# A change to a kernel

A Trainium2 kernel in Tile for eight cores. Each change is traced through the code before it is run; then its result is given, and at the end why.

## The inputs

From the reference program:

~~~python
D_MODEL = 1024
BATCH = 1
SEQ = 1024
DEPTH = 1
MIX_WIDTH = D_MODEL
POOL_CH = D_MODEL // 4
POOL_GROUPS = 4
POOL_GROUP_DIM = POOL_CH // POOL_GROUPS
POOL_WINDOWS = (2, 4, 8, 16)
CONV_CH = D_MODEL // 4
DW_CONV_LEN = 31
MEM_TOKENS = 256
MEM_HEADS = 4
MEM_CH = D_MODEL // 2
MEM_HEAD_DIM = MEM_CH // MEM_HEADS
IN_PROJ_WIDTH = POOL_CH + 2 * CONV_CH + MEM_CH
N_EXPERTS = 64
TOP_K = 8
EXPERT_DIM = D_MODEL // 4
SHARED_DIM = D_MODEL // 4
ROUTED_SCALE = 2.5
MOE_BLOCK = 128
LN_EPS = 1e-5
DEEPNORM_ALPHA = float((2 * DEPTH) ** 0.25)
DEEPNORM_BETA = float((8 * DEPTH) ** -0.25)
kernel_name = "hymba_pool_conformer_memattn_moe_deepnorm"
_drawn_inputs = setup_float32
def setup_float32(seed: int = 0) -> dict:
    key = jax.random.key(0)
    ks = jax.random.split(key, 26)
    f32 = jnp.float32
    nrm = lambda k, shape, scale: jax.random.normal(k, shape, f32) * scale
    L = DEPTH
    return {
        "x": nrm(ks[0], (BATCH, SEQ, D_MODEL), 1.0),
        "mem": nrm(ks[1], (BATCH, MEM_TOKENS, D_MODEL), 1.0),
        "w_in": nrm(ks[2], (L, D_MODEL, IN_PROJ_WIDTH), D_MODEL ** -0.5),
        "w_pool": nrm(ks[3], (L, POOL_GROUPS, POOL_GROUP_DIM, POOL_GROUP_DIM), POOL_GROUP_DIM ** -0.5),
        "pool_scale": 1.0 + nrm(ks[4], (L, POOL_CH), 0.02),
        "w_dw": nrm(ks[5], (L, DW_CONV_LEN, CONV_CH), DW_CONV_LEN ** -0.5),
        "b_dw": nrm(ks[6], (L, CONV_CH), 0.02),
        "conv_norm_g": 1.0 + nrm(ks[7], (L, CONV_CH), 0.02),
        "conv_norm_b": nrm(ks[8], (L, CONV_CH), 0.02),
        "w_kv": nrm(ks[9], (L, D_MODEL, 2 * MEM_CH), D_MODEL ** -0.5),
        "w_out": nrm(ks[10], (L, MIX_WIDTH, D_MODEL), MIX_WIDTH ** -0.5 * DEEPNORM_BETA),
        "ln1_g": 1.0 + nrm(ks[11], (L, D_MODEL), 0.02),
        "ln1_b": nrm(ks[12], (L, D_MODEL), 0.02),
        "w_router": nrm(ks[13], (L, D_MODEL, N_EXPERTS), D_MODEL ** -0.5),
        "router_bias": nrm(ks[14], (L, N_EXPERTS), 0.01),
        "w_gate": nrm(ks[15], (L, N_EXPERTS, D_MODEL, EXPERT_DIM), D_MODEL ** -0.5),
        "w_up": nrm(ks[16], (L, N_EXPERTS, D_MODEL, EXPERT_DIM), D_MODEL ** -0.5),
        "w_down": nrm(ks[17], (L, N_EXPERTS, EXPERT_DIM, D_MODEL), EXPERT_DIM ** -0.5 * DEEPNORM_BETA),
        "w_gate_sh": nrm(ks[18], (L, D_MODEL, SHARED_DIM), D_MODEL ** -0.5),
        "w_up_sh": nrm(ks[19], (L, D_MODEL, SHARED_DIM), D_MODEL ** -0.5),
        "w_down_sh": nrm(ks[20], (L, SHARED_DIM, D_MODEL), SHARED_DIM ** -0.5 * DEEPNORM_BETA),
        "ln2_g": 1.0 + nrm(ks[21], (L, D_MODEL), 0.02),
        "ln2_b": nrm(ks[22], (L, D_MODEL), 0.02),
        "mem_norm_g": 1.0 + nrm(ks[23], (D_MODEL,), 0.02),
        "mem_norm_b": nrm(ks[24], (D_MODEL,), 0.02),
    }
def setup_float32(seed=0):
    import zlib
    import numpy as np
    out = dict(_drawn_inputs(seed))
    spreads = {}
    factors = {'pool_scale': 10.256,
     'b_dw': 3.132,
     'conv_norm_g': 12.042,
     'conv_norm_b': 11.91,
     'ln2_g': 20.662,
     'ln2_b': 21.341,
     'mem_norm_g': 8.0,
     'mem_norm_b': 10.68}
    for name, (base, spread) in spreads.items():
        noise = np.random.default_rng([zlib.crc32(name.encode()), seed]).standard_normal(out[name].shape)
        drawn = base * np.exp(spread * noise) if base else spread * noise
        out[name] = __import__('jax').numpy.asarray(drawn.astype(out[name].dtype))
    for name, factor in factors.items():
        out[name] = (out[name] * factor).astype(out[name].dtype)
    return out
def setup_inputs():
    return {k: jnp.asarray(v).astype(jnp.bfloat16) for k, v in setup_float32(0).items()}
~~~

## The kernel

This version passes the check below. Parts that the changes do not touch are left out, as marked.

~~~python
import numpy as np
import ml_dtypes
import concourse.bass as bass
from concourse import mybir
from concourse.libnrt import PhysicalAddress, get_dma_mask_from_physical, logical_to_physical_core_id
F32 = mybir.dt.float32
F16 = mybir.dt.float16
BF = mybir.dt.bfloat16
U32 = mybir.dt.uint32
I32 = mybir.dt.int32
ALU = mybir.AluOpType
ACTF = mybir.ActivationFunctionType
AX = mybir.AxisListType
ALL8 = ("core_a", "core_b", "hbm")
GROUPS = [list(range(8))]
ALPHA = float(2 ** 0.25)
EPS = 1e-5
CAP = 128
NX = 8
NL = 2
NP = 8 + NX + NL
def input_shard_spec():
    return {"w_kv": (None, None, ALL8)}
def _consts():
    c16 = np.zeros((128, 736), np.float16)
    c16[:, 0:128] = np.eye(128)
    c16[:, 128:256] = np.arange(CAP)[None, :] + 1
    c16[:, 320:448] = CAP
    c16[0:64, 448:512] = np.triu(np.ones((64, 64)), 1)
    c16[0:64, 512] = np.arange(64)
    c16[:, 513] = 1.0
    c16[:, 520:528] = np.arange(8)[None, :] * 128 + np.arange(128)[:, None] + 1
    c16[:, 528:535] = (np.arange(7)[None, :] + 1) * CAP
    c16[:, 544:672] = np.triu(np.ones((128, 128)))
    e = np.arange(64)
    c16[0:64, 515] = e % 8
    c16[0:64, 672:736] = (e[:, None] // 8 == e[None, :] // 8) & (e[:, None] < e[None, :])
    p16 = np.zeros((8, 128, 1032), np.float16)
    p32 = np.zeros((8, 128, 16), np.float32)
    for c in range(8):
        t0 = 128 * c
        for g, w in enumerate((2, 4, 8, 16)):
            lo = w // 2
            hi = w - 1 - lo
            for t in range(128):
                a, b = max(t0 + t - lo, 0), min(t0 + t + hi + 1, 1024)
                for s in range(a, b):
                    v = 1.0 / (b - a) - (1.0 if s == t0 + t else 0.0)
                    r = s - t0
                    if 0 <= r < 128:
                        p16[c, r, g * 128 + t] = v
                    elif r < 0:
                        p16[c, r + 16, 520 + g * 128 + t] = v
                    else:
                        p16[c, r - 128 + 16, 520 + g * 128 + t] = v
        for j in range(8):
            p16[c, 8 * c + j, 512 + j] = 1.0
        p32[c, 0:64, 12] = e // 8 == c
        p32[c, :, 10] = 0.0 if c == 0 else 1.0
        p32[c, :, 11] = 0.0 if c == 7 else 1.0
        p32[c, :, 1:9] = 8 * np.arange(8)[None, :] + c
        p32[c, :, 9] = 1024 + np.arange(128) + 1
# ... lines 63 to 66 left out
def kernel(tc, ins, outs):
# ... lines 68 to 70 left out
    V, S, G, T, SP = nc.vector, nc.scalar, nc.gpsimd, nc.tensor, nc.sync
# ... lines 72 to 79 left out
    with ExitStack() as es:
        dram = es.enter_context(tc.tile_pool(name="dram", bufs=1, space=bass.MemoryType.DRAM))
# ... lines 82 to 86 left out
        def PT(shape, dt=F16):
            return pt.tile(shape, dt, name="t", tag="t")
        def PM(shape, dt=F32):
            return pm.tile(shape, dt, name="m", tag="m")
        def PA(shape, dt=F32):
            return pa.tile(shape, dt, name="a", tag="a")
        def keep(n, cols=512):
            w = PM([128, 512])
            for _ in range(n):
                T.matmul(w[:, 0:cols], ibf, wd_s[:, 0, 0:cols], start=True, stop=True)
        xall = dram.tile([1024, 1024], F16, name="xall")
        part = dram.tile([1152, 1024], BF, name="part")
        aid = cp.tile([128, 2, 128], F16, name="aid")
        c16 = cp.tile([128, 736], F16, name="c16")
        cbf = cp.tile([128, 256], BF, name="cbf")
        p16 = cp.tile([128, 1032], F16, name="p16")
        own = cp.tile([64, 8], F16, name="own")
        p32 = cp.tile([128, 16], F32, name="p32")
        x1 = cp.tile([128, 1024], F16, name="x1")
        pw = cp.tile([128, 4], F32, name="pw")
        wg_e = wp.tile([128, 8, 8, 512], BF, name="wg_e")
        wd_e = wp.tile([128, 8, 2, 1024], BF, name="wd_e")
        wg_s = wp.tile([128, 8, 512], BF, name="wg_s")
        wd_s = wp.tile([128, 2, 1024], BF, name="wd_s")
        hTs = cp.tile([128, 2, 128], F16, name="hTs")
        ln2g = cp.tile([128, 1024], BF, name="ln2g")
        ln2b = cp.tile([128, 1024], BF, name="ln2b")
        ident = c16[:, 0:128]
        iota1 = c16[:, 128:256]
        ibf = cbf[:, 0:128]
        onesbf = cbf[:, 128:256]
        zero = wg_e[:, 4, 0:2, :].rearrange("p k c -> p (k c)")
        V.memset(zero[:], 0.0)
        V.memset(pw[:], -0.5)
        def rstd_of(dst, var_ap, n):
            G.tensor_tensor(dst, var_ap, pw[:, 0:n], ALU.pow)
        with tc.sbuf_pool(name="ap", bufs=1) as ap:
            win = ap.tile([128, 8, 1280], BF, name="win")
            diag = wg_e[:, 6:8].rearrange("p e k c -> p (e k c)")[:, 0:7936].rearrange("p (a k c) -> p a k c", a=2, k=31)
            vecs = ap.tile([2, 128], BF, name="vecs")
            vT = ap.tile([128, 2], BF, name="vT")
            kvg = wd_e[:, 6:8].rearrange("p e t c -> p (e t c)").bitcast(F16).rearrange("p (r f) -> p r f", r=8)
            kvs = ap.tile([128, 512], F16, name="kvs")
            mstk = ExitStack()
            m1 = mstk.enter_context(tc.sbuf_pool(name="m1", bufs=1))
            mem_sb = m1.tile([128, 2, 1024], BF, name="mem_sb")
            wkv = m1.tile([128, 8, 128], BF, name="wkv")
            x_sb = ap.tile([128, 1024], BF, name="x_sb")
            xh = ap.tile([32, 1024], BF, name="xh")
            wout = ap.tile([128, 8, 1024], BF, name="wout")
            wdw = ap.tile([31, 256], BF, name="wdw")
            bdw = ap.tile([1, 256], BF, name="bdw")
            cng = ap.tile([128, 256], BF, name="cng")
            cnb = ap.tile([128, 256], BF, name="cnb")
            wpl = ap.tile([128, 2, 128], BF, name="wpl")
            ln1g = ap.tile([128, 1024], BF, name="ln1g")
            ln1b = ap.tile([128, 1024], BF, name="ln1b")
            wr = ap.tile([128, 8, 64], BF, name="wr")
            rb = ap.tile([128, 64], BF, name="rb")
            V.memset(vecs[:], 0.0)
            rows = wg_e[0:1, 5, :, :].rearrange("p k c -> p (k c)").rearrange("p (i f) -> p i f", i=4)
            gbm = ap.tile([128, 2, 8], BF, name="gbm")
# ... lines 149 to 154 left out
            depth = [3]
            def paced(out_, in_, probe):
                if len(landed) >= depth[0]:
                    SP.reg_load(thr, landed[-depth[0]])
                SP.dma_start(out=out_, in_=in_)
                landed.append(probe.bitcast(I32))
            def load_expert(ev, wgt, wdt, which=(0, 1, 2), eng=None):
                for i in which:
                    dst = wdt if i == 2 else wgt[:, :, i * 256:(i + 1) * 256]
                    src = (wgd, wud, wdd)[i][:, bass.ds(ev, 1), :, :].rearrange("p o k c -> p (o k) c")
                    if eng is not None:
                        eng.dma_start(out=dst, in_=src)
                        landed.append(dst[0:1, 0, 0:2].bitcast(I32))
                        continue
                    for q in range(4):
                        if i == 2:
                            sl = (slice(None), slice(q // 2, q // 2 + 1), slice(512 * (q % 2), 512 * (q % 2) + 512))
                        else:
                            sl = (slice(None), slice(2 * q, 2 * q + 2), slice(None))
                        paced(dst[sl], src[sl], dst[sl][0:1, 0, 0:2])
            def zeros(i):
                n = 2 if i < 4 else 1
                SP.dma_start(out=part[256 * i:256 * i + 128 * n, :].rearrange("(a p) f -> p a f", p=128),
                             in_=zero[:].unsqueeze(1).to_broadcast([128, n, 1024]))
                pass
# ... lines 180 to 198 left out
            SP.dma_start(out=bdw[:], in_=ins["b_dw"][0:1, :])
            def load_wout(c):
                paced(wout[:, 2 * c:2 * c + 2, :], wout_v[:, 2 * c:2 * c + 2, :], wout[0:1, 2 * c, 0:2])
            def load_wpl(g):
                r0 = 64 * (g % 2)
                SP.dma_start(out=wpl[r0:r0 + 64, g // 2, r0:r0 + 64], in_=ins["w_pool"][0, g])
# ... lines 205 to 217 left out
            zeros(0)
            for i, nm in enumerate(("ln1_g", "ln1_b", "ln2_g", "ln2_b")):
                SP.dma_start(out=rows[:, i, :], in_=ins[nm][0:1, :])
                if i == 1:
# ... lines 222 to 233 left out
            ET = mybir.EngineType
            pe_order = ExitStack()
            pe_order.enter_context(tc.manual_schedule(engines={ET.PE}))
            memT = m1.tile([128, 8, 256], BF, name="memT")
            prod = m1.tile([128, 8, 128], F32, name="prod")
            gwh = m1.tile([128, 8, 128], F16, name="gwh")
            gwl = m1.tile([128, 8, 128], F16, name="gwl")
            for q in range(2):
                ps = PT([128, 4, 256], BF)
                for k in range(4):
                    for t in range(2):
                        T.transpose(ps[:, k, 128 * t:128 * t + 128],
                                    mem_sb[:, t, :].rearrange("p (d k) -> p k d", k=8)[:, 4 * q + k, :], ibf)
                S.copy(memT[:, 4 * q:4 * q + 4, :], ps[:])
            for q, E_ in enumerate((V, G)):
                qs = slice(4 * q, 4 * q + 4)
                E_.tensor_tensor(prod[:, qs, :], wkv[:, qs, :], gbm[:, 0, qs].unsqueeze(2).to_broadcast([128, 4, 128]), ALU.mult)
                E_.tensor_copy(gwh[:, qs, :], prod[:, qs, :])
                E_.tensor_tensor(gwl[:, qs, :], prod[:, qs, :], gwh[:, qs, :], ALU.subtract)
            stm = m1.tile([128, 2, 2, 6], F32, name="stm")
            mvm = m1.tile([128, 2, 4], F32, name="mvm")
            dgm = m1.tile([128, 4, 128], F32, name="dgm")
            onef = m1.tile([128, 128], F32, name="onef")
            idf = m1.tile([128, 128], F32, name="idf")
            G.tensor_copy(onef[:], onesbf)
            G.tensor_copy(idf[:], ibf)
            for t in range(2):
                for n in range(2):
# ... lines 262 to 269 left out
            for ct in range(2):
                T.transpose(wps[:, ct, 0:31], wdw[:, ct * 128:(ct + 1) * 128], ibf[0:31, 0:31])
            wdT = ap.tile([128, 2, 32], F32, name="wdT")
            V.tensor_scalar(wdT[:, :, 0:31], wps[:, :, 0:31], 0.5, None, ALU.mult)
            xT = ap.tile([128, 8, 160], BF, name="xT")
            xhT = ap.tile([128, 8, 32], BF, name="xhT")
            ps = PT([128, 8, 128], BF)
            for k in range(8):
                T.transpose(ps[:, k, :], x_sb[:, k * 128:(k + 1) * 128], ibf)
            S.copy(xT[:, :, 16:144], ps[:])
            cb = PM([128, 2])
            kvp = PM([128, 256])
            st = PA([128, 512])
            for k in range(8):
# ... lines 284 to 292 left out
            for i in range(4):
                T.matmul(st[:, i * 128:(i + 1) * 128], onef[:], dgm[:, i, :], start=True, stop=True)
            ps = PT([128, 8, 32], BF)
            for k in range(8):
                T.transpose(ps[:, k, :], xh[:, k * 128:(k + 1) * 128], ibf[0:32, 0:32])
            t0 = m1.tile([128, 256], F32, name="t0")
            t1 = prod[:, 0:2, :].rearrange("p a b -> p (a b)")
            cbs = ap.tile([128, 2], F32, name="cbs")
# ... lines 301 to 316 left out
            a2 = astk.enter_context(tc.sbuf_pool(name="a2", bufs=1, reuse_waits="tile"))
            def taps(ct):
                for k in range(31):
                    if k % 5 in (0, 2):
                        S.activation(diag[:, ct, k, :], ibf, ACTF.Copy, scale=wdT[:, ct, k:k + 1])
                    elif k % 10 == 4:
                        G.tensor_scalar(diag[:, ct, k, :], ibf, wdT[:, ct, k:k + 1], None, ALU.mult)
                    else:
                        V.tensor_scalar(diag[:, ct, k, :], ibf, wdT[:, ct, k:k + 1], None, ALU.mult)
            glu = ap.tile([128, 2, 160], F16, name="glu")
            for ct in range(2):
                va = PM([128, 160])
                vg = PM([128, 160])
                for k in range(8):
                    T.matmul(vg[:], win[:, k, 512 + ct * 128:640 + ct * 128], xT[:, k, :], start=(k == 0), stop=(k == 7))
                for k in range(8):
                    T.matmul(va[:], win[:, k, 256 + ct * 128:384 + ct * 128], xT[:, k, :], start=(k == 0), stop=(k == 7))
                th = ap.tile([128, 160], F32, name="th", tag="th", bufs=2)
# ... lines 335 to 337 left out
            taps(1)
            qps = PM([128, 4, 128])
            for h in range(4):
                for k in range(8):
                    T.matmul(qps[:, h, :], win[:, k, 768 + h * 128:896 + h * 128], xT[:, k, 16:144], start=(k == 0), stop=(k == 7))
            qh = ap.tile([128, 4, 128], F16, name="qh")
            ql = ap.tile([128, 4, 128], F16, name="ql")
            S.copy(qh[:], qps[:])
            V.tensor_tensor(ql[:], qps[:], qh[:], ALU.subtract)
            uo = ap.tile([128, 256], F16, name="uo")
            uh = ap.tile([32, 256], F16, name="uh")
            up = PM([128, 256])
            for k in range(8):
                T.matmul(up[:], xT[:, k, 16:144], win[:, k, 0:256], start=(k == 0), stop=(k == 7))
            S.copy(uo[:], up[:])
            up2 = PM([32, 256])
            for k in range(8):
                T.matmul(up2[:], xhT[:, k, :], win[:, k, 0:256], start=(k == 0), stop=(k == 7))
# ... lines 356 to 361 left out
            vps = PT([128, 2], BF)
            T.transpose(vps[:], vecs[:], ibf[0:2, 0:2])
            V.tensor_copy(vT[:], vps[:])
            vsb = a2.tile([128, 4, 2, 128], F16, name="vsb")
            nm = ap.tile([128, 4], F32, name="nm")
            den = ap.tile([128, 4], F32, name="den")
            rden = ap.tile([128, 4], F32, name="rden")
            pe = a2.tile([128, 4, 256], F32, name="pe")
            pn = a2.tile([128, 4, 256], F16, name="pn")
            pTs = a2.tile([128, 4, 2, 128], F16, name="pTs")
            mxT = ap.tile([128, 8, 128], F16, name="mxT")
            sc_ = 128.0 ** -0.5
            def scores(hp):
                sp_ = PM([128, 2, 256])
                for hh in range(2):
                    h = 2 * hp + hh
                    o = sp_[:, hh, :]
                    T.matmul(o, qh[:, h, :], kvg[:, h, 0:256], start=True, stop=False)
                    T.matmul(o, qh[:, h, :], kvg[:, h, 256:512], start=False, stop=False)
                    T.matmul(o, ql[:, h, :], kvg[:, h, 0:256], start=False, stop=True)
                V.tensor_reduce(nm[:, 2 * hp:2 * hp + 2], sp_[:], AX.X, ALU.max)
                V.tensor_scalar(nm[:, 2 * hp:2 * hp + 2], nm[:, 2 * hp:2 * hp + 2], -sc_, None, ALU.mult)
# ... lines 384 to 390 left out
            def ln_stats(src_list, name):
                st6 = ap.tile([128, len(src_list), 6], F32, name="st6" + name)
                mv = ap.tile([128, 4], F32, name="mv" + name)
                for i, s_ in enumerate(src_list):
                    V.bn_stats(st6[:, i, :], s_)
                V.bn_aggr(mv[:, 0:2], st6[:].rearrange("p a b -> p (a b)"))
                V.tensor_scalar(mv[:, 2:3], mv[:, 1:2], EPS, None, ALU.add)
                rstd_of(mv[:, 3:4], mv[:, 2:3], 1)
                return mv
# ... lines 400 to 402 left out
            for ct in range(2):
                o = cv[:, ct * 128:(ct + 1) * 128]
                T.matmul(o, onesbf[0:1, :], bdw[:, ct * 128:(ct + 1) * 128], start=True, stop=False)
                for k in range(31):
                    T.matmul(o, glu[:, ct, k + 1:k + 129], diag[:, ct, k, :], start=False, stop=(k == 30))
# ... lines 408 to 414 left out
            yl = a2.tile([128, 256], F32, name="yl")
            V.scalar_tensor_tensor(yl[:], cv[:], mv[:, 0:1], cng[:], ALU.subtract, ALU.mult)
            V.scalar_tensor_tensor(yl[:], yl[:], mv[:, 3:4], cnb[:], ALU.mult, ALU.add)
            yth = a2.tile([128, 256], F32, name="yth")
            S.activation(yth[:], yl[:], ACTF.Tanh, scale=0.5)
            yc = ap.tile([128, 256], F16, name="yc")
            V.scalar_tensor_tensor(yc[:], yth[:], 1.0, yl[:], ALU.add, ALU.mult)
            for hp in range(2):
# ... lines 423 to 426 left out
                S.copy(pTs[:, 2 * hp:2 * hp + 2], ps[:].rearrange("p (h t) d -> p h t d", h=2))
            dps = PM([128, 4, 128])
            for g in range(4):
                c0 = (g // 2) * 128
                T.matmul(dps[:, g, :], uo[:, c0:c0 + 128], p16[:, g * 128:(g + 1) * 128], start=True, stop=False)
                T.matmul(dps[:, g, :], uh[:, c0:c0 + 128], p16[0:32, 520 + g * 128:648 + g * 128], start=False, stop=True)
            dT = ap.tile([128, 2, 128], F16, name="dT")
            for g in range(4):
# ... lines 435 to 437 left out
            for n in range(2):
                for i in range(2):
                    T.matmul(mp[n][:], aid[:, i, :], x_sb[:, n * 512:(n + 1) * 512], start=(i == 0), stop=False)
            ops = PM([128, 4, 128])
            for h in range(4):
                for t in range(2):
                    T.matmul(ops[:, h, :], vsb[:, h, t, :], pTs[:, h, t, :], start=(t == 0), stop=(t == 1))
            yp = PM([128, 2, 128])
            for c in range(2):
                T.matmul(yp[:, c, :], wpl[:, c, :], dT[:, c, :], start=True, stop=True)
            for c in range(2):
                V.tensor_scalar(mxT[:, c, :], yp[:, c, :], vT[:, c:c + 1], None, ALU.mult)
            S.copy(mxT[:, 4:6, :], ops[:, 0:2, :])
            V.tensor_copy(mxT[:, 6:8, :], ops[:, 2:4, :])
            for i, t_ in enumerate((ln1g, ln1b)):
                for n in range(2):
                    bps = PM([128, 512])
                    T.matmul(bps[:], onesbf[0:1, :], rows[:, i, n * 512:(n + 1) * 512], start=True, stop=True)
                    S.copy(t_[:, n * 512:(n + 1) * 512], bps[:])
            def project(cs):
                for c in cs:
                    for n in range(2):
                        T.matmul(mp[n][:], mxT[:, c, :], wout[:, c, n * 512:(n + 1) * 512], start=False, stop=False)
# ... lines 461 to 466 left out
            for n in range(2):
                for c in (2, 3):
                    T.matmul(mp[n][:], mxT[:, c, :], wout[:, c, n * 512:(n + 1) * 512], start=False, stop=(c == 3))
            for i, t_ in enumerate((ln2g, ln2b)):
                for n in range(2):
                    bps = PM([128, 512])
                    T.matmul(bps[:], onesbf[0:1, :], rows[:, 2 + i, n * 512:(n + 1) * 512], start=True, stop=True)
                    S.copy(t_[:, n * 512:(n + 1) * 512], bps[:])
            keep(8)
            r1 = a2.tile([128, 1024], F32, name="r1")
            rb2 = a2.tile([128, 64], F32, name="rb2")
# ... lines 478 to 482 left out
            gTa = cp.tile([64, 8, 386], F16, name="gTa")
            with tc.collective(replica_groups=GROUPS, shared_outs=[xall[:], gTa[:]], sems=3) as cc:
# ... lines 485 to 492 left out
                for n in range(2):
                    ps = PT([128, 4, 128])
                    for k in range(4):
                        T.transpose(ps[:, k, :], x1[:].rearrange("p (d k) -> p k d", k=8)[:, 4 * n + k, :], ident)
                    (S.copy if n == 0 else V.tensor_copy)(x1T[:, 4 * n:4 * n + 4, :], ps[:])
                lg = PM([128, 64])
                for k in range(8):
                    T.matmul(lg[:], x1T[:, k, :], wr[:, k, :], start=(k == 0), stop=(k == 7))
                rt = a2.tile([128, 6, 64], F32, name="rt")
                rs_ = a2.tile([128, 12], F32, name="rs_")
                gt = a2.tile([128, 64], F16, name="gt")
                mk = a2.tile([128, 64], F16, name="mk")
# ... lines 505 to 515 left out
                snd = a2.tile([64, 386], F16, name="snd")
                mps = PT([64, 128])
                T.transpose(mps[:], mk[:], ident)
                pfx = PM([64, 128])
                T.matmul(pfx[:], mk[:], c16[:, 544:672], start=True, stop=True)
                gps = PT([64, 128])
                T.transpose(gps[:], gt[:], ident)
# ... lines 523 to 527 left out
                G.memset(snd[:, 385:386], 0.0)
                gu = PM([128, 512])
                for k in range(8):
                    T.matmul(gu[:], x1T[:, k, :], wg_s[:, k, :], start=(k == 0), stop=(k == 7))
                sgs = a2.tile([128, 256], F32, name="sgs")
                hs = a2.tile([128, 256], F16, name="hs")
# ... lines 534 to 551 left out
        rec = [rp.tile([128, 8, 512], BF, name="rec%d" % n) for n in range(2)]
        fst = ExitStack()
        with ExitStack() as bs:
# ... lines 555 to 557 left out
            b6 = bs.enter_context(tc.sbuf_pool(name="b6", bufs=6, reuse_waits="tile"))
            b4 = bs.enter_context(tc.sbuf_pool(name="b4", bufs=4, reuse_waits="tile"))
            cc = fst.enter_context(tc.collective(replica_groups=GROUPS, shared_outs=[rec[0][:], rec[1][:]], sems=2))
            off = bp.tile([64, 2, 8], F32, name="off")
            selo = bp.tile([64, 8, NP], F16, name="selo")
            sel = bp.tile([64, NP], F16, name="sel")
            Psel = bp.tile([128, 8, NP], F32, name="Psel")
            TG = bp.tile([128, 8, NP, 2], F16, name="TG")
            ejs = bp.tile([1, NX + NL + 1], I32, name="ejs")
            def selo_of(lo, hi):
                n = hi - lo
                V.tensor_tensor(selo[:, :, lo:hi], off[:, 1, :].unsqueeze(2).to_broadcast([64, 8, n]),
                                sel[:, lo:hi].unsqueeze(1).to_broadcast([64, 8, n]), ALU.mult)
            def tables(lo, hi):
                n = hi - lo
                psl = PM([128, 8, 2, n])
                for tt in range(8):
                    T.matmul(psl[:, tt, 0, :], gTa[:, tt, 128:256], sel[:, lo:hi], start=True, stop=False)
                    T.matmul(psl[:, tt, 0, :], gTa[:, tt, 256:384], selo[:, tt, lo:hi], start=False, stop=True)
                    T.matmul(psl[:, tt, 1, :], gTa[:, tt, 0:128], sel[:, lo:hi], start=True, stop=True)
                return psl
            def onehot(i):
                R = b2.tile([128, 8, CAP], F16, name="R")
                for tt in range(8):
                    V.tensor_scalar(R[:, tt, :], iota1, Psel[:, tt, i:i + 1], None, ALU.is_equal)
                return R
            def index(i, R, pre=False):
                tb = PM([CAP, 2])
                wk = PM([128, 512]) if i in (0, 1) else None
                for tt in range(8):
                    if wk is not None and (i, tt) != (0, 0):
                        T.matmul(wk[:, 0:128], ibf, wd_s[:, 0, 0:128], start=True, stop=True)
                    T.matmul(tb[:], R[:, tt, :], TG[:, tt, i, :], start=(tt == 0), stop=(tt == 7))
                gi = b6.tile([CAP, 1], U32, name="gi")
                si = b6.tile([CAP, 1], U32, name="si")
                zf = b6.tile([CAP, 2], F32, name="zf")
                V.tensor_scalar(gi[:], tb[:, 0:1], -1.0, 0.0, ALU.add, ALU.max)
                V.tensor_scalar(zf[:, 0:1], tb[:, 0:1], 0.0, p32[:, 9:10], ALU.is_equal, ALU.mult)
                V.scalar_tensor_tensor(si[:], tb[:, 0:1], -1.0, zf[:, 0:1], ALU.add, ALU.add)
                V.tensor_copy(zf[:, 1:2], tb[:, 1:2])
                xg = bp.tile([CAP, 1024], F16, name="xgp") if pre else b4.tile([CAP, 1024], F16, name="xg")
                if pre:
                    return xg, si, zf, gi
                fetch(xg, gi)
                return xg, si, zf, gi
            def fetch(xg, gi):
                G.indirect_dma_start(out=xg[:], out_offset=None, in_=xall[:, :],
                                     in_offset=bass.IndirectOffsetOnAxis(ap=gi[:, 0:1], axis=0))
            ers = {}
            def weights(i):
                if i < 8:
                    return wg_e[:, i], wd_e[:, i]
                if i >= 8 + NX:
                    er = ers[i]
                    return (wg_e[:, bass.ds(er, 1), :, :].rearrange("p o k c -> p (o k) c"),
                            wd_e[:, bass.ds(er, 1), :, :].rearrange("p o k c -> p (o k) c"))
                wgt = b2.tile([128, 8, 512], BF, name="wgx")
                wdt = b2.tile([128, 2, 1024], BF, name="wdx")
                load_expert(SP.value_load(ejs[0:1, i - 8:i - 7], min_val=0, max_val=63), wgt, wdt[:])
                return wgt[:], wdt[:]
            def xpose(xg, pieces=1):
                ps = PT([128, 8, CAP])
                for k in range(8):
                    T.transpose(ps[:, k, :], xg[:, k * 128:(k + 1) * 128], ident)
                xgT = b2.tile([128, 8, CAP], F16, name="xgT")
                n = 8 // pieces
                for k in range(0, 8, n):
                    S.copy(xgT[:, k:k + n, :], ps[:, k:k + n, :])
                return xgT
            def hidden_t(xgT, wg):
                H = PM([128, 512])
                for k in range(8):
                    T.matmul(H[:], xgT[:, k, :], wg[:, k, :], start=(k == 0), stop=(k == 7))
                sg = b2.tile([128, 2, CAP], F32, name="sg")
                sgv = sg[:].rearrange("p a b -> p (a b)")
                S.activation(sgv, H[:, 0:256], ACTF.Silu)
                hh = b2.tile([128, 256], F16, name="hh")
                V.tensor_tensor(hh[:], sgv, H[:, 256:512], ALU.mult)
                return hh
            def flip(hh):
                ps = PT([128, 2, 128])
                for t in range(2):
                    T.transpose(ps[:, t, :], hh[:, t * 128:(t + 1) * 128], ident)
                hT = b2.tile([128, 2, CAP], F16, name="hTf")
                S.copy(hT[:], ps[:])
                return hT
            def hidden(xgT, wg):
                gp = PM([128, 2, CAP])
                up = PM([128, 2, CAP])
                for j in range(2):
                    for k in range(8):
                        T.matmul(gp[:, j, :], wg[:, k, j * 128:(j + 1) * 128], xgT[:, k, :], start=(k == 0), stop=(k == 7))
                sg = b2.tile([128, 2, CAP], F32, name="sg")
                S.activation(sg[:], gp[:], ACTF.Silu)
                for j in range(2):
                    for k in range(8):
                        T.matmul(up[:, j, :], wg[:, k, 256 + j * 128:384 + j * 128], xgT[:, k, :], start=(k == 0), stop=(k == 7))
                hT = b2.tile([128, 2, CAP], BF, name="hT")
                V.tensor_tensor(hT[:], sg[:], up[:], ALU.mult)
                return hT
            def down(hT, wd, zf, si, psum=None):
                y = b3.tile([CAP, 1024], BF, name="y")
                for n in range(2):
                    yp = (psum or PA)([CAP, 512])
                    for t in range(2):
                        T.matmul(yp[:], hT[:, t, :], wd[:, t, n * 512:(n + 1) * 512], start=(t == 0), stop=(t == 1))
                    if n == 0:
                        V.tensor_scalar(y[:, 0:512], yp[:], zf[:, 1:2], None, ALU.mult)
                    else:
                        S.activation(y[:, 512:1024], yp[:], ACTF.Copy, scale=zf[:, 1:2])
                G.indirect_dma_start(out=part[:, :], out_offset=bass.IndirectOffsetOnAxis(ap=si[:, 0:1], axis=0),
                                     in_=y[:], in_offset=None, compute_op=ALU.add)
            def extras():
                cnt = bp.tile([64, 8], F32, name="cnt")
                kk = bp.tile([64, 8], F32, name="kk")
                xe = bp.tile([64, 2], F16, name="xe")
                NT = NX + NL
                V.tensor_copy(cnt[:, 0:1], off[:, 0, 7:8])
                V.tensor_scalar(kk[:, 0:7], c16[0:64, 528:535], cnt[:, 0:1], 0.0, ALU.is_lt, ALU.add, accum_out=cnt[:, 1:2])
                V.tensor_copy(xe[:, 0:1], cnt[:, 1:2])
                V.tensor_tensor(cnt[:, 7:8], cnt[:, 1:2], p32[0:64, 12:13], ALU.mult)
                yield
                slp = PM([64, 1])
                T.matmul(slp[:], c16[0:64, 672:736], xe[:, 0:1], start=True, stop=True)
                V.tensor_copy(cnt[:, 2:3], slp[:])
                V.tensor_scalar(cnt[:, 4:5], cnt[:, 2:3], -1.0, float(NL), ALU.mult, ALU.add)
                V.tensor_scalar(cnt[:, 4:5], cnt[:, 4:5], 0.0, cnt[:, 1:2], ALU.max, ALU.min)
                V.tensor_tensor(cnt[:, 5:6], cnt[:, 1:2], cnt[:, 4:5], ALU.subtract)
                V.tensor_copy(xe[:, 1:2], cnt[:, 5:6])
                yield
                stp = PM([64, 1])
                T.matmul(stp[:], c16[0:64, 448:512], xe[:, 1:2], start=True, stop=True)
                V.tensor_copy(cnt[:, 6:7], stp[:])
                dj = bp.tile([64, NT], F32, name="dj")
                aj = bp.tile([64, NT], F32, name="aj")
                b1 = bp.tile([64, NT], F16, name="b1")
                V.tensor_scalar(dj[:, 0:NX], p32[0:64, 1:1 + NX], cnt[:, 6:7], None, ALU.subtract)
                V.tensor_scalar(dj[:, NX:NT], c16[0:64, 128:128 + NL], -1.0, cnt[:, 2:3], ALU.add, ALU.subtract)
                V.tensor_scalar(aj[:], dj[:], 0.0, None, ALU.is_ge)
                V.scalar_tensor_tensor(sel[:, 8:8 + NX], dj[:, 0:NX], cnt[:, 5:6], aj[:, 0:NX], ALU.is_lt, ALU.mult)
                V.scalar_tensor_tensor(sel[:, 8 + NX:NP], dj[:, NX:NT], cnt[:, 7:8], aj[:, NX:NT], ALU.is_lt, ALU.mult)
                V.tensor_scalar(dj[:, 0:NX], dj[:, 0:NX], cnt[:, 4:5], None, ALU.add)
                V.scalar_tensor_tensor(b1[:], dj[:], 1.0, sel[:, 8:NP], ALU.add, ALU.mult)
                yield
                bjp = PM([128, 2 * NT + 1])
                T.matmul(bjp[:, 0:NT], c16[0:64, 320:448], b1[:], start=True, stop=True)
                T.matmul(bjp[0:1, NT:NT + NX], c16[0:64, 512:513], sel[:, 8:8 + NX], start=True, stop=True)
                T.matmul(bjp[0:1, NT + NX:2 * NT], c16[0:64, 515:516], sel[:, 8 + NX:NP], start=True, stop=True)
                T.matmul(bjp[0:1, 2 * NT:2 * NT + 1], c16[0:64, 513:514], xe[:, 1:2], start=True, stop=True)
                bjs = bp.tile([128, NT], F32, name="bjs")
                V.tensor_copy(ejs[:], bjp[0:1, NT:2 * NT + 1])
                V.tensor_copy(bjs[:], bjp[:, 0:NT])
                selo_of(8, NP)
                yield
                psl = tables(8, NP)
                V.tensor_tensor(Psel[:, :, 8:NP], psl[:, :, 0, :], bjs[:].unsqueeze(1).to_broadcast([128, 8, NT]), ALU.subtract)
                V.tensor_copy(TG[:, :, 8:NP, 1], psl[:, :, 1, :])
                yield
            with tc.manual_schedule(engines={ET.PE, ET.Pool, ET.DVE, ET.Activation, ET.SP}):
                order = [*range(8), 16, 17, 8, 9, 10]
                NF = len(order) - 1
                V.tensor_copy(sel[:, 0:8], own[0:64, :])
                V.tensor_copy(TG[:, :, :, 0], c16[:, 520:528].unsqueeze(2).to_broadcast([128, 8, NP]))
                V.tensor_tensor_scan(off[:, 0, :], gTa[:, :, 384], gTa[:, :, 384], 0.0, ALU.add, ALU.max)
                V.tensor_tensor(off[:, 1, :], off[:, 0, :], gTa[:, :, 384], ALU.subtract)
                selo_of(0, 8)
                psl = tables(0, 8)
                V.tensor_copy(Psel[:, :, 0:8], psl[:, :, 0, :])
                V.tensor_copy(TG[:, :, 0:8, 1], psl[:, :, 1, :])
                tabs = [index(0, onehot(0))]
                R = onehot(1)
                SP.reg_load(thr, R[0:1, 3, 0:2].bitcast(I32))
                landed.clear()
                depth[0] = 6
                load_expert(pid * 8 + 2, wg_e[:, 2], wd_e[:, 2], (2,))
                for e in range(3, 8):
                    load_expert(pid * 8 + e, wg_e[:, e], wd_e[:, e])
                tabs.append(index(1, R))
                R = onehot(2)
                keep(2)
                xT_ = xpose(tabs[0][0], 2)
                keep(2)
                tabs.append(index(2, R))
                ex = extras()
                held = None
                for i in range(NF):
                    wg, wd = weights(order[i])
                    new = [order[p] for p in range(i + 3, min(i + 4, NF))]
                    R = [onehot(p) for p in new]
                    late = order[i] >= 8 + NX
                    h = (hidden_t if late else hidden)(xT_, wg)
                    if held:
                        held[0] = flip(held[0])
                    if i == 5:
                        ers = {q: T.value_load(ejs[0:1, q - 8:q - 7], min_val=0, max_val=7) for q in (16, 17)}
                    xT_ = xpose(tabs[i + 1][0]) if i + 1 < NF else None
                    for p, R_ in zip(new, R):
                        tabs.append(index(p, R_))
                    if held:
                        down(*held)
                    held = [h, wd, tabs[i][2], tabs[i][1]] if late else None
                    if i == NF - 1:
                        f = [PA([128, 512]), PA([128, 512])]
                        for i_ in range(2):
                            T.matmul(f[0][:], aid[:, i_, :], x1[:, 0:512], start=(i_ == 0), stop=False)
                        down(h, wd, tabs[i][2], tabs[i][1], PM)
                    elif not late:
                        down(h, wd, tabs[i][2], tabs[i][1])
                    if i < 5:
                        next(ex)
                tabs.append(index(10, onehot(10), True))
                for n in range(2):
                    ns = slice(n * 512, (n + 1) * 512)
                    for i in range(2 * (1 - n), 2):
                        T.matmul(f[n][:], aid[:, i, :], x1[:, ns], start=(i == 0), stop=False)
                    for t in range(2):
                        T.matmul(f[n][:], hTs[:, t, :], wd_s[:, t, ns], start=False, stop=False)
            nxr = nc.values_load(ejs[0:1, NX + NL:NX + NL + 1], min_val=0, max_val=64)
            def more(j):
                if j >= NX:
                    return
                with tc.If(nxr > 8 * j):
                    landed.clear()
                    xg, si, zf, gi = tabs[NF] if j == 2 else index(8 + j, onehot(8 + j))
                    if j == 2:
                        fetch(xg, gi)
                    wg, wd = weights(8 + j)
                    down(hidden(xpose(xg), wg), wd, zf, si, PM)
                    more(j + 1)
            more(2)
        with tc.sbuf_pool(name="fp", bufs=1) as fp:
            warm = PM([128, 512])
            for i in range(11):
                T.matmul(warm[:], ibf, wd_s[:, 0, 0:512], start=True, stop=True)
            inc = [cc.remote_dma_broadcast_einops(rec[n][:], part[0:1024, n * 512:(n + 1) * 512], remote_sem=cc.sems[n],
                                                  rearrange="R (S p) f -> S p R f") for n in range(2)]
            for n in range(2):
                cc.wait_inc(cc.sems[n], inc[n], acquire=[rec[n][:]])
            fst.close()
            oall = [fp.tile([128, 8, 512], BF, name="oall%d" % n) for n in range(2)]
            fin = ExitStack()
            cc = fin.enter_context(tc.collective(replica_groups=GROUPS, shared_outs=[oall[0][:], oall[1][:]], sems=2))
            st6 = fp.tile([128, 2, 6], F32, name="st6f")
            mv = fp.tile([128, 4], F32, name="mvf")
            r2 = fp.tile([128, 1024], F32, name="r2")
            ob = fp.tile([128, 1024], BF, name="ob")
            for n in range(2):
                ns = slice(n * 512, (n + 1) * 512)
                for r in range(8):
                    T.matmul(f[n][:], ibf, rec[n][:, r, :], start=False, stop=(r == 7))
                V.bn_stats(st6[:, n, :], f[n][:])
            V.bn_aggr(mv[:, 0:2], st6[:].rearrange("p a b -> p (a b)"))
            V.tensor_scalar(mv[:, 2:3], mv[:, 1:2], EPS, None, ALU.add)
            rstd_of(mv[:, 3:4], mv[:, 2:3], 1)
            for n in range(2):
                ns = slice(n * 512, (n + 1) * 512)
# ... lines 814 to 832 left out
~~~

## The check

Each version is built for the chip and then run in the instruction-level simulator with its race detector on. The run must end, and the outputs must be finite and agree with the reference within bounds. A version can fail by a data race, a semaphore race, a deadlock, NaN or inf, wrong values, a read of memory that it has not written, or a refusal by the build. The simulator fills memory that was never written with NaN and refuses most reads of bytes that still belong to an earlier tile. Tile gives a tile its slot at its first write; tiles of one tag take their slots in the order in which the code first writes them, while other ready work may be reordered; a deadlock over slots is found when the kernel is built.

## Change 1, to the kernel above

~~~diff
--- before.py
+++ after.py
@@ -17,7 +17,8 @@
 EPS = 1e-5
 CAP = 128
 NX = 8
-NL = 2
+NL = 4
+NU = 1
 NP = 8 + NX + NL
 def input_shard_spec():
     return {"w_kv": (None, None, ALL8)}
@@ -624,10 +625,12 @@
                 for k in range(0, 8, n):
                     S.copy(xgT[:, k:k + n, :], ps[:, k:k + n, :])
                 return xgT
-            def hidden_t(xgT, wg):
+            def hidden_t(xgT, wg, mid=None):
                 H = PM([128, 512])
                 for k in range(8):
                     T.matmul(H[:], xgT[:, k, :], wg[:, k, :], start=(k == 0), stop=(k == 7))
+                    if mid and k == 3:
+                        down(*mid)
                 sg = b2.tile([128, 2, CAP], F32, name="sg")
                 sgv = sg[:].rearrange("p a b -> p (a b)")
                 S.activation(sgv, H[:, 0:256], ACTF.Silu)
@@ -641,7 +644,7 @@
                 hT = b2.tile([128, 2, CAP], F16, name="hTf")
                 S.copy(hT[:], ps[:])
                 return hT
-            def hidden(xgT, wg):
+            def hidden(xgT, wg, mid=None):
                 gp = PM([128, 2, CAP])
                 up = PM([128, 2, CAP])
                 for j in range(2):
@@ -649,6 +652,8 @@
                         T.matmul(gp[:, j, :], wg[:, k, j * 128:(j + 1) * 128], xgT[:, k, :], start=(k == 0), stop=(k == 7))
                 sg = b2.tile([128, 2, CAP], F32, name="sg")
                 S.activation(sg[:], gp[:], ACTF.Silu)
+                if mid:
+                    down(*mid)
                 for j in range(2):
                     for k in range(8):
                         T.matmul(up[:, j, :], wg[:, k, 256 + j * 128:384 + j * 128], xgT[:, k, :], start=(k == 0), stop=(k == 7))
@@ -714,7 +719,7 @@
                 V.tensor_copy(TG[:, :, 8:NP, 1], psl[:, :, 1, :])
                 yield
             with tc.manual_schedule(engines={ET.PE, ET.Pool, ET.DVE, ET.Activation, ET.SP}):
-                order = [*range(8), 16, 17, 8, 9, 10]
+                order = [*range(8), *range(8 + NX, NP), *range(8, 9 + NU)]
                 NF = len(order) - 1
                 V.tensor_copy(sel[:, 0:8], own[0:64, :])
                 V.tensor_copy(TG[:, :, :, 0], c16[:, 520:528].unsqueeze(2).to_broadcast([128, 8, NP]))
@@ -745,17 +750,17 @@
                     new = [order[p] for p in range(i + 3, min(i + 4, NF))]
                     R = [onehot(p) for p in new]
                     late = order[i] >= 8 + NX
-                    h = (hidden_t if late else hidden)(xT_, wg)
-                    if held:
-                        held[0] = flip(held[0])
+                    h = (hidden_t if late else hidden)(xT_, wg, held)
                     if i == 5:
-                        ers = {q: T.value_load(ejs[0:1, q - 8:q - 7], min_val=0, max_val=7) for q in (16, 17)}
+                        ers = {q: T.value_load(ejs[0:1, q - 8:q - 7], min_val=0, max_val=7) for q in range(8 + NX, NP)}
+                    if i == 7:
+                        wk = PM([128, 16])
+                        for q_, w_ in enumerate(weights(8 + NX)):
+                            T.matmul(wk[:, 8 * q_:8 * q_ + 8], ibf, w_[:, 0, 0:8], start=True, stop=True)
                     xT_ = xpose(tabs[i + 1][0]) if i + 1 < NF else None
                     for p, R_ in zip(new, R):
                         tabs.append(index(p, R_))
-                    if held:
-                        down(*held)
-                    held = [h, wd, tabs[i][2], tabs[i][1]] if late else None
+                    held = (flip(h), wd, tabs[i][2], tabs[i][1]) if late else None
                     if i == NF - 1:
                         f = [PA([128, 512]), PA([128, 512])]
                         for i_ in range(2):
@@ -765,7 +770,7 @@
                         down(h, wd, tabs[i][2], tabs[i][1])
                     if i < 5:
                         next(ex)
-                tabs.append(index(10, onehot(10), True))
+                tabs.append(index(order[NF], onehot(order[NF]), True))
                 for n in range(2):
                     ns = slice(n * 512, (n + 1) * 512)
                     for i in range(2 * (1 - n), 2):
@@ -778,13 +783,13 @@
                     return
                 with tc.If(nxr > 8 * j):
                     landed.clear()
-                    xg, si, zf, gi = tabs[NF] if j == 2 else index(8 + j, onehot(8 + j))
-                    if j == 2:
+                    xg, si, zf, gi = tabs[NF] if j == NU else index(8 + j, onehot(8 + j))
+                    if j == NU:
                         fetch(xg, gi)
                     wg, wd = weights(8 + j)
                     down(hidden(xpose(xg), wg), wd, zf, si, PM)
                     more(j + 1)
-            more(2)
+            more(NU)
         with tc.sbuf_pool(name="fp", bufs=1) as fp:
             warm = PM([128, 512])
             for i in range(11):
~~~

### Trace

1. The diff, hunk by hunk.
 - Constants: `NL` goes from 2 to 4, `NU = 1` is new, and `NP` goes from 18 to 20. This widens `sel`, `selo`, `Psel`, `TG`, `ejs`, `dj`, `aj`, `b1`, `bjs` and the PM tiles `psl` and `bjp`.
 - `hidden_t` and `hidden` take `mid` and call `down(*mid)` inside. That touches PA banks, `y` in b3 and the scatter into `part`.
 - `order` and `NF` are now formed from `NP` and `NU`.
 - Loop: `held` is flipped in its own iteration, `ers` has four registers, and at `i == 7` a new PM tile `wk` takes two matmuls.
 - The prebuilt index, the `more` body and `more(NU)` follow `NU` in place of the literals 10 and 2.

2. Order and tabs. `order` = 0..7, 16, 17, 18, 19, 8, 9, so there are 14 entries and `NF` = 13. Entries 0, 1 and 2 of `tabs` come before the loop. Trip i appends `order[i + 3]` while i+3 < 13: trip 0 appends 3, trip 5 appends position 8 (slot 16), trip 9 appends position 12 (slot 8), and trips 10 to 12 append none. `tabs` then has 13 entries, and `index(order[NF], ...)` puts slot 9 at `tabs[13]`. In `more(1)` the test `j == NU` takes `tabs[NF]`, which is slot 9 = 8 + j. The indices agree.

3. Is any overflow block lost when slot 9 becomes conditional? Slot 8+j on core c serves remote block 8j+c by `p32[c, :, 1:9] = 8 * np.arange(8) + c`. Slot 8 always runs and covers blocks 0..7. Block 8 or above exists only if `nxr > 8`, which is the test for j = 1. The chain then reaches j = 7, that is blocks 56 to 63, as the limit `max_val=64` allows. Nothing is dropped.

4. Local slots with `NL` = 4. `cnt[:, 4:5]` becomes clip(4 − prefix, 0, count), the blocks kept on the owner. `dj[:, NX:NT]` is `c16[0:64, 128:132]` − 1 − prefix; columns 128.. hold 1, 2, 3, 4, so the local numbers are 0 to 3. Take counts 1 and 5 for two experts of one core: the first has prefix 0 and keeps 1; the second has prefix 1 and keeps 3. Its `dj` is −1, 0, 1, 2, and `aj` removes the −1. Two blocks go remote, and their `dj` has `cnt[:, 4:5]` = 3 added, giving block numbers 3 and 4. Each of blocks 0..4 is served once, so the values hold.

5. Widths. NT = 12. `bjp` has 25 fp32 columns: 0..11 offsets, 12..19 expert ids, 20..23 local ids, 24 the total. `ejs` has 13 elements, `bjp[0:1, NT:2 * NT + 1]` is 13, and `nxr` reads element 12. `ers` for q = 16..19 reads elements 8..11. `psl` is 8·2·12·4 = 768 bytes, inside a 2 KiB bank. Each two-matmul group there finishes before another `start` in the bank, so the clearing of bits in a zero region does no damage.

6. An unused slot, say 19 with all `sel` zero: `ejs` gives 0, legal for `max_val=7`. `Psel` is 0, and `iota1` starts at 1, so no row matches. `tb` is 0, `gi` becomes 0 after the max, `si` becomes −1 + 1024 + p + 1 = 1024 + p, below 1152. The weight in `zf` is 0. Nothing is out of bounds.

7. Who writes before the new reads? The generator yields five times and `next(ex)` runs for i = 0..4. `ejs` is copied in the call at i = 3 and `Psel[:, :, 8:NP]` in the call at i = 4. `ers` loads at i = 5, and `onehot(16)` is first called at i = 5. `weights(8 + NX)` at i = 7 uses `ers[16]` from i = 5. All sources precede.

8. The new matmuls at i = 7. `ibf` is 128 columns of bf16; the moving operand `w_[:, 0, 0:8]` is bf16 of 8 columns; the outputs are `wk[:, 0:8]` and `wk[:, 8:16]` in an fp32 PSUM tile. The register-addressed read may touch any of the eight experts, so it waits for their loads. The last of those are issued by `load_expert` for e = 3..7 before the loop, on SP, behind a `reg_load` of `R` and paced on earlier landed DMAs. Could SP wait on this PE instruction? The later SP load of slot 8 needs `ejs` from i = 3 and a `wgx` slot, with no previous holder. No cycle. `wk` is never read, so its slot frees when its writes end.

9. Interleaving in `hidden_t`. At trip 9 the PE order is H k = 0..3, four `down` matmuls into two PA tiles, then H k = 4..7. Would a `start` in `yp` break the open H sum? The Trainium skill says a first matmul clears bits of its own bank over its quadrants only, and two live tiles do not share a bank. H is a PM tile and `yp` a PA tile, so H keeps its bits. In `hidden` at trip 12, `gp` is complete before `down`, and `up` starts after it.

10. Does the in-order PE block on itself there? `yp` waits on earlier readers of PA, which are on DVE and ACT from earlier `down` calls. `held[0]` is `hTf`, copied by ACT at the end of the former trip. On DVE the order is `onehot`, the `y` scale, then the `hh` product; on ACT the `y` scale, then Silu. None of the instructions ahead of the `y` scale needs H k = 4..7. In `hidden`, ACT runs Silu on the finished `gp` first. Pool scatters `y`, then fetches the later `xg`. No engine waits for something placed behind its own waiter.

11. Flip in the same trip: PE does `xpose`, the index matmuls, then the transposes of `hh`. `hh` needs Silu and the product, both behind completed H matmuls. PT tiles are freed by ACT copies in the same order. The tuple `(flip(h), wd, tabs[i][2], tabs[i][1])` matches `down(hT, wd, zf, si)`, since `index` returns xg, si, zf, gi.

12. Slot lifetimes. At trip i, the `zf` and `si` of i−1 are consumed in `hidden_t` before `index` makes those of i+3: at most five of b6's six slots are live. `xg` of i+3 takes the slot of i−1, transposed in trip i−2. `hTf` has two slots: one live across the trip end, and its successor is written after its `down`. `xgT` likewise. In `more`, j = 2..7 takes six more b6 tiles; the last reuses the slot of `tabs[13]`, which was used up at j = 1.

13. The end of the loop. At i = 12, slot 8 is not late, so `held` becomes None after 19 has gone through `down(*mid)`. The two `f` tiles are taken after that `down` has issued its PA use, and slot 8's own `down` uses PM, as do those in `more`. No block of 19 is dropped, and the open `f` groups are not displaced.

14. Space. Growth is about 64 bytes each for `Psel` and `TG`, 32 for `selo` and a few tens elsewhere. The printed tiles of this phase come to roughly 201,000 bytes per partition against about 208 KiB, some declarations being left out. The gap is well over 5 KiB.

15. Weighing. No fault was found on any place traced. The riskiest new access is `down(*mid)` within the open H group; it closes on `yp = (psum or PA)([CAP, 512])`, a bank apart from H, with `hTf` ready from the former trip. The early register-addressed touch at i = 7 is next and closes on `ers` being loaded at i = 5. The remaining doubt is the unseen pool sizes. The forecast is that the version passes.

Verdict before the run: it passes the check (chance of passing: 88 in 100).

### Result

The version deadlocked.

~~~text
concourse.bass_interp.DeadlockException: Deadlock detected!
Tile gi_2508 (needed by I-2489, BassTileConditionalBlock from kernel.py::784) is waiting for a slot of tag 'gi' (without tag= or offset=, a tile's tag is its name) of pool 'b6' (bufs=6); only 1 of that tag's slots is held (by gi_2366), but this control-flow block can't start until as many are free as its body uses.
If the tiles on a line above must be live at the same time, raise bufs= for their tag or give some of them another tag.
Core 0 deadlocked waiting for tile slot gi_2508 (space=SB, bytes=4096, tag=Some("gi_b6_923")) in instruction I-2489
~~~

## Trying a fix

The message says that the conditional block I-2489 cannot start until as many slots of tag 'gi' in b6 are free as its body uses, while gi_2366 holds one of six. `more(j + 1)` at j = 1 opens that block, nested in the one that `more(NU)` opens. At j = 1 the outer block takes `tabs[NF]`, whose `gi` was written before that outer block and is read inside it by `fetch`, and the message shows it still held when the nested block is to start. The nested arms j = 2..7 call `index` six times and need six slots: 6 + 1 = 7 against 6. With `more(2)` the arms j = 3..7 needed five, and 5 + 1 = 6 fitted. `NU = 1` set it off. A repair can supply a seventh slot; `si` and `zf` are held the same way, in the same pool. Raising `bufs` of b6 serves all three tags and keeps every index call unchanged.

~~~diff
--- before.py
+++ after.py
@@ -557,5 +557,5 @@
             b2 = bs.enter_context(tc.sbuf_pool(name="b2", bufs=2, reuse_waits="tile"))
             b3 = bs.enter_context(tc.sbuf_pool(name="b3", bufs=3, reuse_waits="tile"))
-            b6 = bs.enter_context(tc.sbuf_pool(name="b6", bufs=6, reuse_waits="tile"))
+            b6 = bs.enter_context(tc.sbuf_pool(name="b6", bufs=7, reuse_waits="tile"))
             b4 = bs.enter_context(tc.sbuf_pool(name="b4", bufs=4, reuse_waits="tile"))
             cc = fst.enter_context(tc.collective(replica_groups=GROUPS, shared_outs=[rec[0][:], rec[1][:]], sems=2))
~~~

Seven slots hold the prebuilt `gi`, `si` and `zf` together with the six sets of the arms j = 2..7, so the block can start. The cost is three tags of 32 bytes, 96 bytes per partition. `xgp` is first written inside the block, and the block's other pools have no tile held across its start. What remains is an unseen space limit or a value or race fault that the deadlock hid, since nothing after the block was reached. Chance of passing: 88 in 100.

The patched version passed the check.

The run confirms that a seventh slot clears the deadlock and that no second fault lay behind it; the patched version was not run on a chip. The patch cures the fault, keeps all of the change, adds no order and costs 96 bytes per partition. "no tile held across its start" is too wide: `bp` holds `Psel` and `TG`, of whose tags the body makes no tile. Taking the prebuilt `gi`, `si` and `zf` from `bp`, like `xgp`, is another place to mend, which was not run.

## Why change 1 failed

The deciding rule stands in the message: a control-flow block waits until as many slots of a tag are free as its body uses. The slot of a tile written before an outer block and read inside it, ahead of a nested block that does not use that tile, cannot count among the nested block's free slots, because it is still held: here `gi_2366`. Every other `gi` made before the block is last read by the `fetch` of its own `index` call. Before the change the body made one tile of each tag fewer, which filled `b6` exactly.

On a chip. The build stops while the instructions are being ordered, so no program exists and nothing reaches a chip.

The trace in hindsight. Step 12 went wrong: "In `more`, j = 2..7 takes six more b6 tiles; the last reuses the slot of `tabs[13]`, which was used up at j = 1." The count of six was right. The unchecked assumption was that the slot of `tabs[13]` is released at j = 1, so that it could serve j = 7. A Tile `If` is scheduled as one discrete unit, and its slots are asked for before it starts.

Step 15's "No fault was found on any place traced" rests on that false close. Step 10's "No engine waits for something placed behind its own waiter" covered only the unrolled loop, not the conditional block. Step 14's space account left room for the patched version, which passed.

To carry over. When a change lengthens a Tile conditional body or moves a prebuilt tile into its reach, look for tiles written outside it but last read inside. For each tag that has such a tile, and of which a block nested in the body makes tiles without using that one, add these tiles to those that the whole nested block makes; the sum must not exceed `bufs`. Do not count on the body to free a tile written outside it. Where a tag has no tile held from outside, its body may make more tiles than `bufs` and reuse the slots among them: the patched body makes six `xg` in `b4` with `bufs=4`, and it passed.
